# A change to a kernel

A Trainium2 kernel in Tile for eight cores. Each change is traced through the code before it is run; then its result is given, and at the end why.

## The inputs

From the reference program:

~~~python
D_MODEL = 1024
BATCH = 1
SEQ = 1024
DEPTH = 2
D_BRANCH = D_MODEL
S5_GROUP = 16
S5_GROUPS = D_BRANCH // S5_GROUP
S5_STATE = 64
S5_DT_MIN = 1e-3
S5_DT_MAX = 1e-1
POOL_WINDOWS = (2, 4, 8, 16)
POOL_GROUP = D_BRANCH // len(POOL_WINDOWS)
CONV_EXPAND = 2
D_CONV = CONV_EXPAND * D_MODEL
CONV_WIDTH = 3
N_EVEN = (DEPTH + 1) // 2
N_ODD = DEPTH // 2
RMS_EPS = 1e-6
kernel_name = "hybrid_s5_pool_shortconv_trunk"
~~~

The reference program's inputs, by name, type and shape, before any split over the cores:

~~~text
x: bfloat16 [1, 1024, 1024]
norm_g: bfloat16 [2, 1024]
final_g: bfloat16 [1024]
ev_w_in: bfloat16 [1, 1024, 4096]
ev_w_out: bfloat16 [1, 2048, 1024]
s5_a_re: bfloat16 [1, 64, 64]
s5_a_im: bfloat16 [1, 64, 64]
s5_log_dt: bfloat16 [1, 64]
s5_b_re: bfloat16 [1, 64, 64, 16]
s5_b_im: bfloat16 [1, 64, 64, 16]
s5_c_re: bfloat16 [1, 64, 16, 64]
s5_c_im: bfloat16 [1, 64, 16, 64]
s5_d: bfloat16 [1, 1024]
s5_w_glu: bfloat16 [1, 1024, 2048]
s5_b_glu: bfloat16 [1, 2048]
pool_w: bfloat16 [1, 4, 256, 256]
pool_scale: bfloat16 [1, 1024]
sc_w_in: bfloat16 [1, 1024, 8192]
sc_conv_w: bfloat16 [1, 3, 2048]
sc_conv_b: bfloat16 [1, 2048]
sc_w_out: bfloat16 [1, 2048, 1024]
~~~

## The kernel

This version passes the check below. Parts that the changes do not touch are left out, as marked.

~~~python
import math
import numpy as np
import concourse.bass as bass
from concourse import mybir
ACT = mybir.ActivationFunctionType
ALU = mybir.AluOpType
F32 = mybir.dt.float32
BF16 = mybir.dt.bfloat16
G = [list(range(8))]
SH = ("core_a", "core_b", "hbm")
MAGIC = 12582912.0
TWO_PI = 6.283185
T = 8
C = 128
def input_shard_spec():
    return {
        "s5_a_re": (None, SH, None),
        "s5_a_im": (None, SH, None),
        "s5_log_dt": (None, SH),
        "s5_b_re": (None, SH, None, None),
        "s5_b_im": (None, SH, None, None),
        "s5_c_re": (None, SH, None, None),
# ... lines 23 to 27 left out
    }
def _consts(nc):
    ident = np.eye(128, dtype=np.float32)
    f = np.zeros((128, 9 * 4 + C + 32), np.float32)
# ... lines 32 to 52 left out
def kernel(tc, ins, outs):
    nc = tc.nc
    out = outs[0]
    V, S, P, PE = nc.vector, nc.scalar, nc.gpsimd, nc.tensor
    SP = nc.sync
    def gate(dma, on):
        tc.add_manual_dep(
            dma.ins, on.ins.name,
            mybir.DependencyInfo(mybir.DependencyClass.Sync, mybir.DependencyReason.DATA),
            reason="prefetch order",
        )
    k_ident, k_consts, k_windows = _consts(nc)
    pid = nc.partition_id()
    with tc.sbuf_pool(name="keep", bufs=1) as kp, tc.manual_schedule():
        xo = kp.tile([128, 1024], BF16, name="xo")
        SP.dma_start(out=xo[:], in_=ins["x"][0][bass.ds(pid * 128, 128), :])
        vr1 = kp.tile([12, 128], BF16, name="vr1")
        vr2 = kp.tile([26, 128], BF16, name="vr2")
        ld = kp.tile([4, 2], BF16, name="ld")
        identf = kp.tile([128, 256], F32, name="identf")
        S.dma_start(out=identf[:], in_=k_ident[:, :])
        S.dma_start(out=vr1[4:8, :], in_=ins["s5_a_re"][0].rearrange("(q g) p -> q (g p)", g=2))
        S.dma_start(out=vr1[8:12, :], in_=ins["s5_a_im"][0].rearrange("(q g) p -> q (g p)", g=2))
        g0 = kp.tile([128, 1024], BF16, name="g0")
        SP.dma_start(out=g0[:], in_=ins["norm_g"][0:1, :].to_broadcast([128, 1024]))
        SP.dma_start(out=ld[:], in_=ins["s5_log_dt"][0].rearrange("(q g) -> q g", g=2))
        kc = kp.tile([128, 36 + C + 32], F32, name="kc")
        P.dma_start(out=kc[:], in_=k_consts[:, :])
        bri = kp.tile([128, 2, 4, 16], BF16, name="bri")
        cri = kp.tile([128, 2, 2, 64], BF16, name="cri")
        w_in = kp.tile([128, 4, 8, 128], BF16, name="w_in")
        def load_w_in(o):
            return SP.dma_start(
                out=w_in[:, o],
                in_=ins["ev_w_in"][0][:, bass.ds(pid * 128 + o * 1024, 128)].rearrange("(k p) n -> p k n", p=128))
# ... lines 88 to 93 left out
        w_glu = kp.tile([128, 8, 2048], BF16, name="w_glu")
        w_pool = kp.tile([128, 8, 256], BF16, name="w_pool")
        w_out = kp.tile([128, 16, 1024], BF16, name="w_out")
        w_sc = kp.tile([128, 8, 4, 256], BF16, name="w_sc")
        wtab = kp.tile([128, 20], F32, name="wtab")
        xr = kp.tile([128, 2, 512], BF16, name="xr")
        g1 = kp.tile([128, 512], BF16, name="g1")
        fg = kp.tile([128, 512], BF16, name="fg")
        hT = kp.tile([128, 2, 8, 512], BF16, name="hT")
        hTo = kp.tile([128, 2, 512], BF16, name="hTo")
        gas = kp.tile([128, 8, 128], BF16, name="gas")
        gar = kp.tile([128, 8, 128], BF16, name="gar")
        gds = kp.tile([128, 8, 2, 128], BF16, name="gds")
        gdr = kp.tile([128, 8, 2, 128], BF16, name="gdr")
        ys = kp.tile([128, 8, 128], BF16, name="ys")
        yr = kp.tile([128, 8, 128], BF16, name="yr")
        ident = kp.tile([128, 128], BF16, name="ident")
        VA = kp.tile([128, 12], F32, name="VA")
        VB = kp.tile([128, 26], F32, name="VB")
        VH = kp.tile([128, 8], F32, name="VH")
        junk = kp.tile([128, 1024], BF16, name="junk")
        ss = kp.tile([128, 8], F32, name="ss")
        rstd = kp.tile([128, 8], F32, name="rstd")
        rin = kp.tile([128, 4], F32, name="rin")
        mhalf = kp.tile([128, 1], F32, name="mhalf")
        hpi = kp.tile([128, 1], F32, name="hpi")
        h1 = kp.tile([128, 2, 512], F32, name="h1")
        pairm = identf[:, 128:256]
        hT1 = hT[:].rearrange("p a r f -> p (a r f)").rearrange("p (j r f) -> p j r f", j=4, r=8)
        hT2 = hT[:].rearrange("p h r f -> p h (r f)").rearrange("p h (a r f) -> p h a r f", a=2, r=8)
        def hT_rhs(k, th):
            return hT1[:, k // 2, th * 4 : th * 4 + 4, (k % 2) * 128 : (k % 2) * 128 + 128]
        with tc.psum_pool(name="ps", bufs=1) as ps, tc.sbuf_pool(name="s5", bufs=1) as sp:
            bt = sp.tile([128, 2, 8, 4, 32], BF16, name="bt")
            D = sp.tile([128, 2, 9, 4, 32], BF16, name="D")
            KL = sp.tile([128, 8, 32], BF16, name="KL")
            dg = sp.tile([128, 32], BF16, name="dg")
            sv = sp.tile([128, 2, 4, C], BF16, name="sv")
            decay = sp.tile([128, 4, C], F32, name="decay")
            def clear_half(t_):
                for g in range(2):
                    P.memset(t_[64 * g : 64 * g + 64, :, :, :, 16 - 16 * g : 32 - 16 * g].rearrange("p r k q h -> p (r k q) h"), 0.0)
            with tc.collective(replica_groups=G, shared_outs=[hT[:]], sems=4) as cc:
# ... lines 137 to 139 left out
                xs = sp.tile([128, 1024], BF16, name="xs", tag="xs")
# ... lines 141 to 144 left out
                vps = ps.tile([128, 12], BF16, name="vps", tag="wa", bufs=1)
# ... lines 146 to 149 left out
                dt_ = sp.tile([128, 4], F32, name="dt_")
                S.activation(out=dt_[:], in_=VA[:, 0:4], func=ACT.Exp)
                AR, AI = VA[:, 4:8], VA[:, 8:12]
                tps = []
                for j in range(4):
                    xq = slice(256 * j, 256 * j + 256)
                    V.scalar_tensor_tensor(out=xs[:, xq], in0=xo[:, xq], scalar=rstd[:, 0:1], in1=g0[:, xq], op0=ALU.mult, op1=ALU.mult)
                    tp = ps.tile([128, 2, 128], BF16, name="tp%d" % j, tag="by"[j % 2], bufs=2)
# ... lines 158 to 162 left out
                    if j == 1:
                        ldr = sp.tile([128, 4], F32, name="ldr")
                        V.tensor_tensor(out=ldr[:], in0=AR, in1=dt_[:], op=ALU.mult)
                        phi = sp.tile([128, 4], F32, name="phi")
                        V.scalar_tensor_tensor(out=phi[:], in0=AI, scalar=1.0 / (2 * math.pi), in1=dt_[:], op0=ALU.mult, op1=ALU.mult)
                        kk = kc[:, 0:36].rearrange("p (k q) -> p k q", q=4)
                        ek = sp.tile([128, 9, 4], F32, name="ek")
                        V.tensor_tensor(out=ek[:], in0=kk, in1=ldr[:].unsqueeze(1).to_broadcast([128, 9, 4]), op=ALU.mult)
                        S.activation(out=ek[:], in_=ek[:], func=ACT.Exp)
                        ph = sp.tile([128, 36], F32, name="ph")
                        rn = sp.tile([128, 36], F32, name="rn")
# ... lines 174 to 177 left out
                cps = ps.tile([128, 2, 128], BF16, name="cps", tag="wb", bufs=1)
# ... lines 179 to 189 left out
                pabs = sp.tile([128, 36], F32, name="pabs")
                sc = sp.tile([128, 2, 9, 4], F32, name="sc")
# ... lines 192 to 194 left out
                cm = sp.tile([128, 3, 4, 16], BF16, name="cm")
# ... lines 196 to 198 left out
                t4 = sp.tile([128, 8, 4], F32, name="t4")
# ... lines 200 to 203 left out
                chp = sp.tile([128, 4, C], F32, name="chp")
                cha = sp.tile([128, 4, C], F32, name="cha", tag="xd")
                chr_ = sp.tile([128, 4, C], F32, name="chr_", tag="xe")
                V.tensor_tensor(out=chp[:], in0=kc[:, 36 : 36 + C].unsqueeze(1).to_broadcast([128, 4, C]),
                                in1=ph[:, 32:36].unsqueeze(2).to_broadcast([128, 4, C]), op=ALU.mult)
                L = sp.tile([128, 2, 9, 4], F32, name="L")
                V.tensor_tensor(out=L[:, 0], in0=ek[:], in1=sc[:, 1], op=ALU.mult)
                V.tensor_tensor(out=L[:, 1], in0=ek[:], in1=sc[:, 0], op=ALU.mult)
                Lx = sp.tile([128, 2, 9, 4, 16], BF16, name="Lx")
# ... lines 213 to 224 left out
                b4 = sp.tile([128, 4, 4, 16], F32, name="b4")
                bb = sp.tile([128, 2, 4, 16], BF16, name="bb")
# ... lines 227 to 232 left out
                def powers(dst, kn, br_, bi_, nbr):
                    lre, lim = Lx[:, 0, 0:kn], Lx[:, 1, 0:kn]
                    bre = br_.unsqueeze(1).to_broadcast([128, kn, 4, 16])
                    bim = bi_.unsqueeze(1).to_broadcast([128, kn, 4, 16])
                    p = [sp.tile([128, kn, 4, 16], BF16, name="bp%d" % i, tag="bp%d" % i) for i in range(4)]
                    V.tensor_tensor(out=p[0][:], in0=lre, in1=bre, op=ALU.mult)
                    V.tensor_tensor(out=p[1][:], in0=lim, in1=bim, op=ALU.mult)
                    V.tensor_tensor(out=p[2][:], in0=lre, in1=bim, op=ALU.mult)
                    for g in range(2):
                        pr = slice(64 * g, 64 * g + 64)
                        V.tensor_tensor(out=dst[pr, 0, :, :, 16 * g : 16 * g + 16], in0=p[0][pr], in1=p[1][pr], op=ALU.subtract)
                    if nbr is not None:
                        bre = nbr.unsqueeze(1).to_broadcast([128, kn, 4, 16])
                    V.tensor_tensor(out=p[3][:], in0=lim, in1=bre, op=ALU.mult)
                    for g in range(2):
                        pr = slice(64 * g, 64 * g + 64)
                        V.tensor_tensor(out=dst[pr, 1, :, :, 16 * g : 16 * g + 16], in0=p[3][pr], in1=p[2][pr],
                                        op=ALU.add if nbr is None else ALU.subtract)
                powers(bt, 8, bb[:, 0], bb[:, 1], None)
                V.tensor_scalar(out=chr_[:], in0=chp[:], scalar1=MAGIC, scalar2=MAGIC, op0=ALU.add, op1=ALU.subtract)
                V.tensor_tensor(out=chp[:], in0=chp[:], in1=chr_[:], op=ALU.subtract)
                trig = sp.tile([128, 2, 4, C], BF16, name="trig")
# ... lines 255 to 258 left out
                for j in range(4):
                    cc.wait_inc(cc.sems[j], incs[j], acquire=[hT1[:, j]])
            for o in (1, 3):
                gate(load_w_in(o), trig1)
# ... lines 263 to 271 left out
            for k in range(4):
                d = SP.dma_start(out=w_glu[:, 2 * k : 2 * k + 2, :],
                                 in_=ins["s5_w_glu"][0][k * 256 : k * 256 + 256, :].rearrange("(k p) n -> p k n", p=128))
            SP.dma_start(out=w_pool[:], in_=ins["pool_w"][0].rearrange("g (k p) n -> p (g k) n", p=128))
            def proj(tiles, o, ks):
                for k in ks:
                    for th in range(2):
                        PE.matmul(out=tiles[th][:].rearrange("p (r f) -> p r f", r=4), lhsT=w_in[:, o, k, :], rhs=hT_rhs(k, th),
                                  start=(k == 0), stop=(k == 7))
            def pair(nm, tag):
                return [ps.tile([128, 512], F32, name="%s%d" % (nm, th), tag=tag, bufs=2) for th in range(2)]
            lo, hi = range(4), range(4, 8)
            wrm = ps.tile([128, 512], F32, name="wrm", tag="wa", bufs=1)
            for i in range(9):
                PE.matmul(out=wrm[:], lhsT=ident[:], rhs=g0[:, 0:512], start=True, stop=True)
            vps2 = ps.tile([128, 26], BF16, name="vps2", tag="wb", bufs=1)
            WBp = [ps.tile([128, 8, 128], BF16, name="WBp%d" % r, tag=("wa", "wb")[r], bufs=1) for r in range(2)]
            WB = sp.tile([128, 2, 8, 128], BF16, name="WB")
            u = sp.tile([128, 1024], BF16, name="u")
# ... lines 291 to 300 left out
            proj(ua, 0, range(4, 6))
            proj(ub_, 2, range(4, 6))
            for r in range(2):
                for k in range(8):
                    PE.transpose(out=WBp[r][:, k, :], in_=bt[:, r, k].rearrange("p q f -> p (q f)"), identity=ident[:])
                (S.copy if r else V.tensor_copy)(out=WB[:, r], in_=WBp[r][:])
            proj(ua, 0, range(6, 8))
            S.copy(out=u[:, 0:512], in_=ua[0][:])
            V.tensor_copy(out=u[:, 512:1024], in_=ua[1][:])
            V.tensor_scalar(out=dg[:], in0=kc[:, 36 + C :], scalar1=VB[:, 16:17], scalar2=None, op0=ALU.mult)
            proj(ub_, 2, range(6, 8))
            V.tensor_scalar(out=cm[:, 2], in0=cm[:, 0], scalar1=-1.0, scalar2=None, op0=ALU.mult)
            powers(D, 9, cm[:, 0], cm[:, 1], cm[:, 2])
            W = [ps.tile([128, 2, 512], F32, name="W%d" % i, tag=("wa", "wb")[i], bufs=1) for i in range(2)]
            Wb = sp.tile([128, 2, 4, C], BF16, name="Wb", tag="xs")
            for r in range(2):
# ... lines 317 to 321 left out
                V.tensor_copy(out=Wb[:, r, 2:4], in_=W[1][:, :, r * C : r * C + C])
            S.copy(out=decay[:, :, 1:C], in_=ek[:, 8, :].unsqueeze(2).to_broadcast([128, 4, C - 1]))
            klp = ps.tile([128, 8, 32], F32, name="klp", tag="b", bufs=2)
# ... lines 325 to 332 left out
            N = 1024
            ub = sp.tile([128, 16 + N], F32, name="ub", tag="xc")
            pa = sp.tile([128, 16 + N], F32, name="pa", tag="xa")
            pb = sp.tile([128, 16 + N], F32, name="pb", tag="xb")
            for t_ in (ub, pa, pb):
                P.memset(t_[:, 0:16], 0.0)
            wre, wim = Wb[:, 0], Wb[:, 1]
            m = [sp.tile([128, 4, C], BF16, name="m%d" % i, tag="bp%d" % i) for i in range(4)]
            vr = sp.tile([128, 2, 4, C], BF16, name="vr", tag="xd")
            rr = sp.tile([128, 2, 4, C], BF16, name="rr", tag="xe")
# ... lines 343 to 352 left out
            for th in range(2):
                S.copy(out=ub[:, 16 + th * 512 : 528 + th * 512], in_=ub_[th][:])
# ... lines 355 to 361 left out
            V.tensor_tensor(out=sv[:, 1, :, 1:C], in0=m[2][:, :, 0:e], in1=m[3][:, :, 0:e], op=ALU.add)
            def gates(o, view):
                gm = pair("gm%d" % o, "b")
                proj(gm, o, range(8))
                for th in range(2):
                    S.activation(out=view[:, :, th * 64 : th * 64 + 64],
                                 in_=gm[th][:].rearrange("p (s f) -> p s f", s=8), func=ACT.Silu)
            gma = pair("gma", "b")
            proj(gma, 1, lo)
            yp = [ps.tile([128, 4, C], F32, name="yp%d" % b, tag="y", bufs=2) for b in range(2)]
# ... lines 372 to 378 left out
            V.scalar_tensor_tensor(out=pb[:, 16:], in0=pa[:, 14 : 14 + N], scalar=wtab[:, 1:2], in1=pa[:, 16:], op0=ALU.mult, op1=ALU.add)
# ... lines 380 to 397 left out
            proj(gma, 1, hi)
            for th in range(2):
                S.activation(out=gas[:, :, th * 64 : th * 64 + 64],
                             in_=gma[th][:].rearrange("p (s f) -> p s f", s=8), func=ACT.Silu)
            gal = V.tensor_scalar(out=gas[:], in0=gas[:], scalar1=0.5, scalar2=None, op0=ALU.mult)
            gates(3, gds[:, :, 0, :])
            gdl = V.tensor_scalar(out=gds[:, :, 0, :], in0=gds[:, :, 0, :], scalar1=VB[:, 17:18], scalar2=None, op0=ALU.mult)
            def load_w_out(k):
                return SP.dma_start(out=w_out[:, 4 * k : 4 * k + 4, :],
                                    in_=ins["ev_w_out"][0][512 * k : 512 * k + 512, :].rearrange("(k p) n -> p k n", p=128))
            def load_w_sc(o):
                return SP.dma_start(
                    out=w_sc[:, :, o, :],
                    in_=ins["sc_w_in"][0][:, bass.ds(pid * 256 + o * 2048, 256)].rearrange("(k p) n -> p k n", p=128))
            with tc.collective(replica_groups=G, shared_outs=[gar[:], yr[:], gdr[:]], sems=3) as cc:
                incs, trg = [], []
                for i, (d_, s_) in enumerate(((yr, ys), (gar, gas), (gdr, gds))):
# ... lines 415 to 417 left out
                for i, d_ in enumerate((yr, gar, gdr)):
                    cc.wait_inc(cc.sems[i], incs[i], acquire=[d_[:]])
            load_w_out(2)
            gate(load_w_out(3), gal)
# ... lines 422 to 432 left out
        psx = tc.psum_pool(name="psm", bufs=1)
        with tc.sbuf_pool(name="l1", bufs=1) as lp:
            w_so = lp.tile([128, 16, 1024], BF16, name="w_so")
            fs = lp.tile([128, 2, 512], BF16, name="fs")
            halves = (slice(0, 256), slice(256, 512))
            def square(src, i):
                for a in range(2):
                    S.activation(out=junk[:, halves[a]], in_=src[:, halves[a]], func=ACT.Square, accum_out=ss[:, 2 * i + a : 2 * i + a + 1])
            def pair_mean(ps, i, tag, bufs):
                sq = ps.tile([128, 1], F32, name="sq%d" % i, tag=tag, bufs=bufs)
                for a in range(2):
                    PE.matmul(out=sq[:], lhsT=pairm, rhs=ss[:, 2 * i + a : 2 * i + a + 1], start=(a == 0), stop=(a == 1))
                V.tensor_scalar(out=rin[:, i : i + 1], in0=sq[:], scalar1=1e-6, scalar2=None, op0=ALU.add)
                P.tensor_tensor(out=rstd[:, 1 + i : 2 + i], in0=rin[:, i : i + 1], in1=mhalf[:], op=ALU.pow)
            def scale(src, i, gvec, dst):
                for a in range(2):
                    V.scalar_tensor_tensor(out=dst[:, halves[a]], in0=src[:, halves[a]], scalar=rstd[:, 1 + i : 2 + i],
                                           in1=gvec[:, halves[a]], op0=ALU.mult, op1=ALU.mult)
            def residual(dst, psum, res):
                for a in range(2):
                    V.tensor_tensor(out=dst[:, halves[a]], in0=psum[:, halves[a]], in1=res[:, halves[a]], op=ALU.add)
            with psx as ps, tc.sbuf_pool(name="mid", bufs=1) as sp:
                yab = sp.tile([128, 16, 128], BF16, name="yab")
                xs = sp.tile([128, 2, 512], BF16, name="xs")
                op = [ps.tile([128, 512], F32, name="op%d" % h, tag="op%d" % h, bufs=1) for h in range(2)]
                with tc.collective(replica_groups=G, shared_outs=[hT[:]], sems=3) as cc:
                    for ot in range(8):
                        gp = ps.tile([128, 2, 128], F32, name="gp", tag="gp", bufs=2)
# ... lines 461 to 464 left out
                        sg = sp.tile([128, 128], F32, name="sg", tag="sg", bufs=3)
                        S.activation(out=sg[:], in_=gp[:, 1, :], func=ACT.Tanh, bias=VH[:, ot : ot + 1], scale=0.5)
                        t1 = sp.tile([128, 128], F32, name="t1", tag="t1", bufs=3)
# ... lines 468 to 472 left out
                        pp = ps.tile([128, 4, 128], F32, name="pp", tag="pp", bufs=2)
# ... lines 474 to 478 left out
                        V.tensor_tensor(out=yab[:, 8 + 4 * hf : 12 + 4 * hf, :], in0=pp[:], in1=gdr[:, 4 * hf : 4 * hf + 4, 0, :], op=ALU.mult)
                    def oproj(h, k, first, last):
                        for n in range(2):
                            PE.matmul(out=op[h][64 * n : 64 * n + 64, :], lhsT=yab[:, k, h * 64 : h * 64 + 64],
                                      rhs=w_out[:, k, n * 512 : n * 512 + 512], start=first, stop=last)
                    def transposes(h):
                        tp = [ps.tile([128, 2, 128], BF16, name="tp%d" % a, tag="pp", bufs=2) for a in range(2)]
                        for c in range(4):
                            PE.transpose(out=tp[c // 2][:, c % 2, :], in_=xs[:, h, c * 128 : c * 128 + 128], identity=ident[:])
                        S.copy(out=hTo[:, h, 0:256], in_=tp[0][:].rearrange("p k f -> p (k f)"))
                        return V.tensor_copy(out=hTo[:, h, 256:512], in_=tp[1][:].rearrange("p k f -> p (k f)"))
                    def gather(h, a=None):
                        if a is None:
                            return cc.remote_dma_broadcast_einops(
                                hT2[:, h], hTo[:, h].rearrange("p (a f) -> p a f", a=2), remote_sem=cc.sems[2], repeat="R p a f -> S p a R f")
                        return cc.remote_dma_broadcast_einops(
                            hT2[:, h, a], hTo[:, h, 256 * a : 256 * a + 256], remote_sem=cc.sems[a], repeat="R p f -> S p R f")
# ... lines 496 to 508 left out
                    for k in order[12:]:
# ... lines 510 to 512 left out
                    wrm = ps.tile([128, 512], F32, name="wrm2", tag="gp", bufs=2)
                    def warm(n):
                        for i in range(n):
                            PE.matmul(out=wrm[:], lhsT=ident[:], rhs=g0[:, 0:512], start=True, stop=True)
                    warm(4)
                    pair_mean(ps, 1, "sq", 1)
                    scale(h1[:, 1], 1, g1, xs[:, 1])
                    e1 = transposes(1)
                    i1 = gather(1)
                    for a in range(2):
                        cc.wait_inc(cc.sems[a], i0[a], acquire=[hT2[:, 0, a]])
                    cc.wait_inc(cc.sems[2], i1, acquire=[hT[:, 1]])
                for o in (3, 1):
                    gate(load_w_sc(o), e0)
# ... lines 527 to 530 left out
            with tc.psum_pool(name="ps3", bufs=1) as ps, tc.sbuf_pool(name="p4", bufs=1) as sp:
                y2s = sp.tile([128, 2, 2, 8, 64], BF16, name="y2s")
                y2r = sp.tile([128, 2, 2, 8, 64], BF16, name="y2r")
                fr = w_glu[:, 0:4, :].rearrange("p (h a) f -> p h (a f)", h=2)
                vv = [sp.tile([128, 2 + 1024], BF16, name="v%d" % ct) for ct in range(2)]
                for ct in range(2):
                    V.memset(vv[ct][:, 0:2], 0.0)
                fo = [ps.tile([128, 512], F32, name="fo%d" % h, tag="fo%d" % h, bufs=1) for h in range(2)]
                def conv_block(th, ct, hook=(None, None)):
                    v = vv[ct]
                    pt = {}
                    for o in (0, 2, 3, 1):
                        p_ = ps.tile([128, 512], F32, name="p%d" % o, tag="pt", bufs=5)
                        for i, k in enumerate((0, 1, 4, 5, 2, 3, 6, 7)):
                            n, c = k // 4, k % 4
                            PE.matmul(out=p_[:].rearrange("p (r f) -> p r f", r=8), lhsT=w_sc[:, k, o, ct * 128 : ct * 128 + 128],
                                      rhs=hT2[:, th, c // 2, :, (c % 2) * 128 + n * 64 : (c % 2) * 128 + n * 64 + 64], start=(i == 0), stop=(i == 7))
                        pt[o] = p_
                        if o == hook[0]:
                            hook[1]()
                    xin = sp.tile([128, 512], BF16, name="xin", tag="xin", bufs=2)
                    S.copy(out=xin[:], in_=pt[0][:])
                    b0 = 2 + th * 512
                    V.tensor_tensor(out=v[:, b0 : b0 + 512], in0=pt[2][:], in1=xin[:], op=ALU.mult)
                    sg = sp.tile([128, 512], BF16, name="sgl", tag="sgl", bufs=2)
                    S.activation(out=sg[:], in_=pt[3][:], func=ACT.Silu)
                    c0 = sp.tile([128, 512], BF16, name="c0", tag="c0", bufs=2)
                    c1 = sp.tile([128, 512], BF16, name="c1", tag="c1", bufs=2)
                    V.tensor_scalar(out=c0[:], in0=v[:, b0 : b0 + 512], scalar1=VB[:, 22 + ct : 23 + ct], scalar2=VB[:, 24 + ct : 25 + ct], op0=ALU.mult, op1=ALU.add)
                    V.scalar_tensor_tensor(out=c1[:], in0=v[:, b0 - 1 : b0 + 511], scalar=VB[:, 20 + ct : 21 + ct], in1=c0[:], op0=ALU.mult, op1=ALU.add)
                    V.scalar_tensor_tensor(out=c0[:], in0=v[:, b0 - 2 : b0 + 510], scalar=VB[:, 18 + ct : 19 + ct], in1=c1[:], op0=ALU.mult, op1=ALU.add)
                    V.tensor_tensor(out=c0[:], in0=c0[:], in1=sg[:], op=ALU.mult)
                    V.tensor_tensor(out=y2s[:, th, ct].rearrange("p s f -> p (s f)"), in0=pt[1][:], in1=c0[:], op=ALU.mult)
                def out_proj(th, ct):
                    for r in range(8):
                        for n in range(2):
                            PE.matmul(out=fo[th][64 * n : 64 * n + 64, :], lhsT=y2r[:, th, ct, r, :], rhs=w_so[:, 2 * r + ct, n * 512 : n * 512 + 512],
                                      start=(ct == 0 and r == 0), stop=(ct == 1 and r == 7))
                with tc.collective(replica_groups=G, shared_outs=[y2r[:], fr], sems=6) as cc:
                    incs = {}
                    def send(th, ct):
                        i = 2 * th + ct
                        incs[i] = cc.remote_dma_broadcast_einops(
                            y2r[:, th, ct], y2s[:, th, ct], remote_sem=cc.sems[i], rearrange="R p S f -> S p R f")
                    def recv(th, ct):
                        i = 2 * th + ct
                        cc.wait_inc(cc.sems[i], incs[i], acquire=[y2r[:, th, ct]])
                    def finish(th):
                        residual(h1[:, th], fo[th], h1[:, th])
                        square(h1[:, th], 2 + th)
                    def finish2(th):
                        pair_mean(ps, 2 + th, "sq", 1)
                        scale(h1[:, th], 2 + th, fg, fs[:, th])
                        incs[4 + th] = cc.remote_dma_broadcast_einops(
                            fr[:, th].rearrange("p (r f) -> p r f", r=8), fs[:, th], remote_sem=cc.sems[4 + th], repeat="R p f -> S p R f")
                    def store(th):
                        cc.wait_inc(cc.sems[4 + th], incs[4 + th], acquire=[fr[:, th]])
                        for n in range(2):
                            SP.dma_start(out=out[0][th * 512 : th * 512 + 512, n * 512 : n * 512 + 512].rearrange("(r t) f -> t r f", t=64),
                                         in_=fr[64 * n : 64 * n + 64, th].rearrange("p (r f) -> p r f", r=8))
                    conv_block(0, 0)
# ... lines 592 to 601 left out
                    conv_block(1, 1, (0, lambda: finish2(0)))
# ... lines 603 to 612 left out
~~~

## The check

Each version is built for the chip and then run in the instruction-level simulator with its race detector on. The run must end, and the outputs must be finite and agree with the reference within bounds. A version can fail by a data race, a semaphore race, a deadlock, NaN or inf, wrong values, a read of memory that it has not written, or a refusal by the build. The simulator fills memory that was never written with NaN and refuses most reads of bytes that still belong to an earlier tile. Tile gives a tile its slot at its first write; tiles of one tag take their slots in the order in which the code first writes them, while other ready work may be reordered; a deadlock over slots is found when the kernel is built.

## Change 1, to the kernel above

~~~diff
--- before.py
+++ after.py
@@ -204,7 +204,7 @@
                 chp = sp.tile([128, 4, C], F32, name="chp")
                 cha = sp.tile([128, 4, C], F32, name="cha", tag="xd")
                 chr_ = sp.tile([128, 4, C], F32, name="chr_", tag="xe")
-                V.tensor_tensor(out=chp[:], in0=kc[:, 36 : 36 + C].unsqueeze(1).to_broadcast([128, 4, C]),
+                P.tensor_tensor(out=chp[:], in0=kc[:, 36 : 36 + C].unsqueeze(1).to_broadcast([128, 4, C]),
                                 in1=ph[:, 32:36].unsqueeze(2).to_broadcast([128, 4, C]), op=ALU.mult)
                 L = sp.tile([128, 2, 9, 4], F32, name="L")
                 V.tensor_tensor(out=L[:, 0], in0=ek[:], in1=sc[:, 1], op=ALU.mult)
@@ -230,27 +230,32 @@
                 V.tensor_tensor(out=b4[:, 3], in0=fim, in1=bri[:, 0], op=ALU.mult)
                 V.tensor_tensor(out=bb[:, 0], in0=b4[:, 0], in1=b4[:, 1], op=ALU.subtract)
                 V.tensor_tensor(out=bb[:, 1], in0=b4[:, 2], in1=b4[:, 3], op=ALU.add)
-                def powers(dst, kn, br_, bi_, nbr):
+                def products(kn, br_, bi_, nbr, eng, nm):
                     lre, lim = Lx[:, 0, 0:kn], Lx[:, 1, 0:kn]
-                    bre = br_.unsqueeze(1).to_broadcast([128, kn, 4, 16])
-                    bim = bi_.unsqueeze(1).to_broadcast([128, kn, 4, 16])
-                    p = [sp.tile([128, kn, 4, 16], BF16, name="bp%d" % i, tag="bp%d" % i) for i in range(4)]
-                    V.tensor_tensor(out=p[0][:], in0=lre, in1=bre, op=ALU.mult)
-                    V.tensor_tensor(out=p[1][:], in0=lim, in1=bim, op=ALU.mult)
-                    V.tensor_tensor(out=p[2][:], in0=lre, in1=bim, op=ALU.mult)
+                    bre, bim, nre = (b_.unsqueeze(1).to_broadcast([128, kn, 4, 16]) for b_ in (br_, bi_, nbr))
+                    def prod(i, a, b):
+                        p_ = sp.tile([128, kn, 4, 16], BF16, name=nm + str(i), tag=nm + str(i))
+                        eng.tensor_tensor(out=p_[:], in0=a, in1=b, op=ALU.mult)
+                        return p_
+                    return prod, lre, lim, bre, bim, nre
+                def spread(dst, r, a, b, op, eng):
                     for g in range(2):
                         pr = slice(64 * g, 64 * g + 64)
-                        V.tensor_tensor(out=dst[pr, 0, :, :, 16 * g : 16 * g + 16], in0=p[0][pr], in1=p[1][pr], op=ALU.subtract)
-                    if nbr is not None:
-                        bre = nbr.unsqueeze(1).to_broadcast([128, kn, 4, 16])
-                    V.tensor_tensor(out=p[3][:], in0=lim, in1=bre, op=ALU.mult)
-                    for g in range(2):
-                        pr = slice(64 * g, 64 * g + 64)
-                        V.tensor_tensor(out=dst[pr, 1, :, :, 16 * g : 16 * g + 16], in0=p[3][pr], in1=p[2][pr],
-                                        op=ALU.add if nbr is None else ALU.subtract)
-                powers(bt, 8, bb[:, 0], bb[:, 1], None)
+                        eng.tensor_tensor(out=dst[pr, r, :, :, 16 * g : 16 * g + 16], in0=a[pr], in1=b[pr], op=op)
+                P.tensor_scalar(out=cm[:, 2], in0=cm[:, 0], scalar1=-1.0, scalar2=None, op0=ALU.mult)
+                prod, lre, lim, bre, bim, nre = products(9, cm[:, 0], cm[:, 1], cm[:, 2], P, "dp")
+                dp2 = prod(2, lre, bim)
+                dp3 = prod(3, lim, nre)
+                prod, lre, lim, bre, bim, _ = products(8, bb[:, 0], bb[:, 1], bb[:, 0], V, "bp")
+                bp0 = prod(0, lre, bre)
+                bp1 = prod(1, lim, bim)
+                bp2 = prod(2, lre, bim)
+                spread(bt, 0, bp0, bp1, ALU.subtract, V)
+                bp3 = prod(3, lim, bre)
+                spread(bt, 1, bp2, bp3, ALU.add, V)
                 V.tensor_scalar(out=chr_[:], in0=chp[:], scalar1=MAGIC, scalar2=MAGIC, op0=ALU.add, op1=ALU.subtract)
-                V.tensor_tensor(out=chp[:], in0=chp[:], in1=chr_[:], op=ALU.subtract)
+                P.tensor_tensor(out=chp[:], in0=chp[:], in1=chr_[:], op=ALU.subtract)
+                spread(D, 1, dp3, dp2, ALU.subtract, P)
                 trig = sp.tile([128, 2, 4, C], BF16, name="trig")
                 sinT, cosT = trig[:, 0], trig[:, 1]
                 S.activation(out=cha[:], in_=chp[:], func=ACT.Abs)
@@ -258,8 +263,6 @@
                 S.activation(out=sinT, in_=chp[:], func=ACT.Sin, scale=TWO_PI)
                 for j in range(4):
                     cc.wait_inc(cc.sems[j], incs[j], acquire=[hT1[:, j]])
-            for o in (1, 3):
-                gate(load_w_in(o), trig1)
             for i, (d_, s_) in enumerate((
                 (vr2[0:16, :], ins["s5_b_glu"][0].rearrange("(k p) -> k p", p=128)),
                 (vr2[16:17, :], ins["s5_d"][:, :]),
@@ -269,6 +272,8 @@
                 (wtab[:], k_windows[bass.ds(pid, 1), :, :].rearrange("o p n -> (o p) n")),
             )):
                 SP.dma_start(out=d_, in_=s_)
+            for o in (1, 3):
+                gate(load_w_in(o), trig1)
             for k in range(4):
                 d = SP.dma_start(out=w_glu[:, 2 * k : 2 * k + 2, :],
                                  in_=ins["s5_w_glu"][0][k * 256 : k * 256 + 256, :].rearrange("(k p) n -> p k n", p=128))
@@ -282,7 +287,7 @@
                 return [ps.tile([128, 512], F32, name="%s%d" % (nm, th), tag=tag, bufs=2) for th in range(2)]
             lo, hi = range(4), range(4, 8)
             wrm = ps.tile([128, 512], F32, name="wrm", tag="wa", bufs=1)
-            for i in range(9):
+            for i in range(4):
                 PE.matmul(out=wrm[:], lhsT=ident[:], rhs=g0[:, 0:512], start=True, stop=True)
             vps2 = ps.tile([128, 26], BF16, name="vps2", tag="wb", bufs=1)
             WBp = [ps.tile([128, 8, 128], BF16, name="WBp%d" % r, tag=("wa", "wb")[r], bufs=1) for r in range(2)]
@@ -298,19 +303,26 @@
             PE.transpose(out=vps2[:], in_=vr2[:], identity=ident[0:26, 0:26])
             S.copy(out=VB[:], in_=vps2[:])
             S.activation(out=VH[:], in_=vps2[:, 8:16], func=ACT.Copy, scale=0.5)
-            proj(ua, 0, range(4, 6))
-            proj(ub_, 2, range(4, 6))
+            proj(ua, 0, range(4, 8))
             for r in range(2):
                 for k in range(8):
                     PE.transpose(out=WBp[r][:, k, :], in_=bt[:, r, k].rearrange("p q f -> p (q f)"), identity=ident[:])
-                (S.copy if r else V.tensor_copy)(out=WB[:, r], in_=WBp[r][:])
-            proj(ua, 0, range(6, 8))
-            S.copy(out=u[:, 0:512], in_=ua[0][:])
-            V.tensor_copy(out=u[:, 512:1024], in_=ua[1][:])
+            for th in range(2):
+                S.copy(out=u[:, 512 * th : 512 * th + 512], in_=ua[th][:])
+            V.tensor_copy(out=WB[:, 0], in_=WBp[0][:])
+            S.copy(out=WB[:, 1], in_=WBp[1][:])
             V.tensor_scalar(out=dg[:], in0=kc[:, 36 + C :], scalar1=VB[:, 16:17], scalar2=None, op0=ALU.mult)
-            proj(ub_, 2, range(6, 8))
-            V.tensor_scalar(out=cm[:, 2], in0=cm[:, 0], scalar1=-1.0, scalar2=None, op0=ALU.mult)
-            powers(D, 9, cm[:, 0], cm[:, 1], cm[:, 2])
+            prod, lre, lim, bre, bim, _ = products(9, cm[:, 0], cm[:, 1], cm[:, 2], V, "bp")
+            bp0 = prod(0, lre, bre)
+            bp1 = prod(1, lim, bim)
+            spread(D, 0, bp0, bp1, ALU.subtract, V)
+            proj(ub_, 2, range(4, 6))
+            N = 1024
+            ub = sp.tile([128, 16 + N], F32, name="ub", tag="xc")
+            pa = sp.tile([128, 16 + N], F32, name="pa", tag="xa")
+            pb = sp.tile([128, 16 + N], F32, name="pb", tag="xb")
+            for t_ in (ub, pa, pb):
+                P.memset(t_[:, 0:16], 0.0)
             W = [ps.tile([128, 2, 512], F32, name="W%d" % i, tag=("wa", "wb")[i], bufs=1) for i in range(2)]
             Wb = sp.tile([128, 2, 4, C], BF16, name="Wb", tag="xs")
             for r in range(2):
@@ -319,8 +331,11 @@
                         PE.matmul(out=W[q // 2][:, q % 2, r * C : r * C + C], lhsT=WB[32 * q : 32 * q + 32, r, T - 1 - t, :],
                                   rhs=uv[32 * q : 32 * q + 32, :, t], start=(t == 0), stop=(t == T - 1))
                 S.copy(out=Wb[:, r, 0:2], in_=W[0][:, :, r * C : r * C + C])
-                V.tensor_copy(out=Wb[:, r, 2:4], in_=W[1][:, :, r * C : r * C + C])
+                S.copy(out=Wb[:, r, 2:4], in_=W[1][:, :, r * C : r * C + C])
             S.copy(out=decay[:, :, 1:C], in_=ek[:, 8, :].unsqueeze(2).to_broadcast([128, 4, C - 1]))
+            proj(ub_, 2, range(6, 8))
+            for th in range(2):
+                S.copy(out=ub[:, 16 + th * 512 : 528 + th * 512], in_=ub_[th][:])
             klp = ps.tile([128, 8, 32], F32, name="klp", tag="b", bufs=2)
             for r in range(2):
                 for q in range(4):
@@ -330,12 +345,6 @@
                 qs = slice(32 * q, 32 * q + 32)
                 PE.matmul(out=klp[qs, 0, :], lhsT=ident[qs, qs], rhs=dg[qs, :], start=False, stop=True, skip_group_check=True)
             S.copy(out=KL[:], in_=klp[:])
-            N = 1024
-            ub = sp.tile([128, 16 + N], F32, name="ub", tag="xc")
-            pa = sp.tile([128, 16 + N], F32, name="pa", tag="xa")
-            pb = sp.tile([128, 16 + N], F32, name="pb", tag="xb")
-            for t_ in (ub, pa, pb):
-                P.memset(t_[:, 0:16], 0.0)
             wre, wim = Wb[:, 0], Wb[:, 1]
             m = [sp.tile([128, 4, C], BF16, name="m%d" % i, tag="bp%d" % i) for i in range(4)]
             vr = sp.tile([128, 2, 4, C], BF16, name="vr", tag="xd")
@@ -350,8 +359,6 @@
                 V.tensor_tensor_scan(out=rr[:, r].rearrange("p q c -> p (q c)"),
                                      data0=decay[:].rearrange("p q c -> p (q c)"), data1=vr[:, r].rearrange("p q c -> p (q c)"),
                                      initial=0.0, op0=ALU.mult, op1=ALU.add)
-            for th in range(2):
-                S.copy(out=ub[:, 16 + th * 512 : 528 + th * 512], in_=ub_[th][:])
             P.tensor_tensor(out=pa[:, 16:], in0=ub[:, 16:], in1=ub[:, 15 : 15 + N], op=ALU.add)
             e = C - 1
             V.tensor_tensor(out=m[0][:], in0=cosT, in1=rr[:, 0], op=ALU.mult)
@@ -368,6 +375,10 @@
                                  in_=gm[th][:].rearrange("p (s f) -> p s f", s=8), func=ACT.Silu)
             gma = pair("gma", "b")
             proj(gma, 1, lo)
+            proj(gma, 1, hi)
+            for th in range(2):
+                S.activation(out=gas[:, :, th * 64 : th * 64 + 64],
+                             in_=gma[th][:].rearrange("p (s f) -> p s f", s=8), func=ACT.Silu)
             yp = [ps.tile([128, 4, C], F32, name="yp%d" % b, tag="y", bufs=2) for b in range(2)]
             for b in range(2):
                 for k in range(4 * b + 4):
@@ -376,6 +387,7 @@
                         qs = slice(32 * q, 32 * q + 32)
                         PE.matmul(out=yp[b][qs, t0 - 4 * b : 4, :], lhsT=KL[qs, k, :], rhs=uT[qs, t0 - k : 4 * b + 4 - k, :],
                                   start=(k == 0), stop=False, skip_group_check=True)
+            gal = V.tensor_scalar(out=gas[:], in0=gas[:], scalar1=0.5, scalar2=None, op0=ALU.mult)
             V.scalar_tensor_tensor(out=pb[:, 16:], in0=pa[:, 14 : 14 + N], scalar=wtab[:, 1:2], in1=pa[:, 16:], op0=ALU.mult, op1=ALU.add)
             V.scalar_tensor_tensor(out=pa[:, 16:], in0=pb[:, 12 : 12 + N], scalar=wtab[:, 2:3], in1=pb[:, 16:], op0=ALU.mult, op1=ALU.add)
             V.scalar_tensor_tensor(out=pb[:, 16:], in0=pa[:, 8 : 8 + N], scalar=wtab[:, 3:4], in1=pa[:, 16:], op0=ALU.mult, op1=ALU.add)
@@ -395,11 +407,6 @@
                     gel = S.activation(
                         out=ys[:, :, h * 64 : h * 64 + 64].rearrange("p s (j t) -> p t s j", t=T)[:, 4 * b : 4 * b + 4],
                         in_=yp[b][:, :, h * 64 : h * 64 + 64].rearrange("p t (s j) -> p t s j", j=8), func=ACT.Gelu_apprx_tanh)
-            proj(gma, 1, hi)
-            for th in range(2):
-                S.activation(out=gas[:, :, th * 64 : th * 64 + 64],
-                             in_=gma[th][:].rearrange("p (s f) -> p s f", s=8), func=ACT.Silu)
-            gal = V.tensor_scalar(out=gas[:], in0=gas[:], scalar1=0.5, scalar2=None, op0=ALU.mult)
             gates(3, gds[:, :, 0, :])
             gdl = V.tensor_scalar(out=gds[:, :, 0, :], in0=gds[:, :, 0, :], scalar1=VB[:, 17:18], scalar2=None, op0=ALU.mult)
             def load_w_out(k):
@@ -411,14 +418,14 @@
                     in_=ins["sc_w_in"][0][:, bass.ds(pid * 256 + o * 2048, 256)].rearrange("(k p) n -> p k n", p=128))
             with tc.collective(replica_groups=G, shared_outs=[gar[:], yr[:], gdr[:]], sems=3) as cc:
                 incs, trg = [], []
-                for i, (d_, s_) in enumerate(((yr, ys), (gar, gas), (gdr, gds))):
+                for i, (d_, s_) in enumerate(((gar, gas), (yr, ys), (gdr, gds))):
                     pat = "R p S a f -> S p R a f" if i == 2 else "R p S f -> S p R f"
                     incs.append(cc.remote_dma_broadcast_einops(d_[:], s_[:], remote_sem=cc.sems[i], rearrange=pat))
                     trg.append(cc.last_trigger)
-                for i, d_ in enumerate((yr, gar, gdr)):
+                for i, d_ in enumerate((gar, yr, gdr)):
                     cc.wait_inc(cc.sems[i], incs[i], acquire=[d_[:]])
             load_w_out(2)
-            gate(load_w_out(3), gal)
+            gate(load_w_out(3), gel)
             gate(load_w_out(0), gdl)
             load_w_out(1)
             for h in range(2):
@@ -451,13 +458,48 @@
             def residual(dst, psum, res):
                 for a in range(2):
                     V.tensor_tensor(out=dst[:, halves[a]], in0=psum[:, halves[a]], in1=res[:, halves[a]], op=ALU.add)
-            with psx as ps, tc.sbuf_pool(name="mid", bufs=1) as sp:
+            with psx as ps, tc.sbuf_pool(name="mid", bufs=1) as sp, tc.sbuf_pool(name="p4", bufs=1) as sp4:
                 yab = sp.tile([128, 16, 128], BF16, name="yab")
                 xs = sp.tile([128, 2, 512], BF16, name="xs")
-                op = [ps.tile([128, 512], F32, name="op%d" % h, tag="op%d" % h, bufs=1) for h in range(2)]
+                op = [ps.tile([128, 512], F32, name="op%d" % h, tag="fo%d" % h, bufs=1) for h in range(2)]
+                y2s = sp4.tile([128, 2, 2, 8, 64], BF16, name="y2s")
+                y2r = sp4.tile([128, 2, 2, 8, 64], BF16, name="y2r")
+                fr = w_glu[:, 0:4, :].rearrange("p (h a) f -> p h (a f)", h=2)
+                vv = [sp4.tile([128, 2 + 1024], BF16, name="v%d" % ct) for ct in range(2)]
+                for ct in range(2):
+                    V.memset(vv[ct][:, 0:2], 0.0)
+                def conv_block(th, ct, hook={}):
+                    v = vv[ct]
+                    pt = {}
+                    for o in (0, 2, 3, 1):
+                        p_ = ps.tile([128, 512], F32, name="p%d" % o, tag="pt", bufs=5)
+                        for i, k in enumerate((0, 1, 4, 5, 2, 3, 6, 7)):
+                            n, c = k // 4, k % 4
+                            PE.matmul(out=p_[:].rearrange("p (r f) -> p r f", r=8), lhsT=w_sc[:, k, o, ct * 128 : ct * 128 + 128],
+                                      rhs=hT2[:, th, c // 2, :, (c % 2) * 128 + n * 64 : (c % 2) * 128 + n * 64 + 64], start=(i == 0), stop=(i == 7))
+                        pt[o] = p_
+                        hook.get(o, int)()
+                    xin = sp4.tile([128, 512], BF16, name="xin", tag="xin", bufs=2)
+                    S.copy(out=xin[:], in_=pt[0][:])
+                    b0 = 2 + th * 512
+                    V.tensor_tensor(out=v[:, b0 : b0 + 512], in0=pt[2][:], in1=xin[:], op=ALU.mult)
+                    sg = sp4.tile([128, 512], BF16, name="sgl", tag="sgl", bufs=2)
+                    S.activation(out=sg[:], in_=pt[3][:], func=ACT.Silu)
+                    c0 = sp4.tile([128, 512], BF16, name="c0", tag="c0", bufs=2)
+                    c1 = sp4.tile([128, 512], BF16, name="c1", tag="c1", bufs=2)
+                    V.tensor_scalar(out=c0[:], in0=v[:, b0 : b0 + 512], scalar1=VB[:, 22 + ct : 23 + ct], scalar2=VB[:, 24 + ct : 25 + ct], op0=ALU.mult, op1=ALU.add)
+                    V.scalar_tensor_tensor(out=c1[:], in0=v[:, b0 - 1 : b0 + 511], scalar=VB[:, 20 + ct : 21 + ct], in1=c0[:], op0=ALU.mult, op1=ALU.add)
+                    V.scalar_tensor_tensor(out=c0[:], in0=v[:, b0 - 2 : b0 + 510], scalar=VB[:, 18 + ct : 19 + ct], in1=c1[:], op0=ALU.mult, op1=ALU.add)
+                    V.tensor_tensor(out=c0[:], in0=c0[:], in1=sg[:], op=ALU.mult)
+                    V.tensor_tensor(out=y2s[:, th, ct].rearrange("p s f -> p (s f)"), in0=pt[1][:], in1=c0[:], op=ALU.mult)
+                def out_proj(th, ct):
+                    for r in range(8):
+                        for n in range(2):
+                            PE.matmul(out=fo[th][64 * n : 64 * n + 64, :], lhsT=y2r[:, th, ct, r, :], rhs=w_so[:, 2 * r + ct, n * 512 : n * 512 + 512],
+                                      start=(ct == 0 and r == 0), stop=(ct == 1 and r == 7))
                 with tc.collective(replica_groups=G, shared_outs=[hT[:]], sems=3) as cc:
                     for ot in range(8):
-                        gp = ps.tile([128, 2, 128], F32, name="gp", tag="gp", bufs=2)
+                        gp = ps.tile([128, 2, 128], F32, name="gp", tag="pt", bufs=5)
                         for s in (1, 0):
                             for k in range(8):
                                 PE.matmul(out=gp[:, s, :], lhsT=w_glu[:, k, s * 1024 + ot * 128 : s * 1024 + ot * 128 + 128],
@@ -470,7 +512,7 @@
                         if ot < 5 or ot > 6:
                             continue
                         hf = ot - 5
-                        pp = ps.tile([128, 4, 128], F32, name="pp", tag="pp", bufs=2)
+                        pp = ps.tile([128, 4, 128], F32, name="pp", tag="pt", bufs=5)
                         for i in range(4):
                             o2 = 4 * hf + i
                             for kt in range(2):
@@ -482,7 +524,7 @@
                             PE.matmul(out=op[h][64 * n : 64 * n + 64, :], lhsT=yab[:, k, h * 64 : h * 64 + 64],
                                       rhs=w_out[:, k, n * 512 : n * 512 + 512], start=first, stop=last)
                     def transposes(h):
-                        tp = [ps.tile([128, 2, 128], BF16, name="tp%d" % a, tag="pp", bufs=2) for a in range(2)]
+                        tp = [ps.tile([128, 2, 128], BF16, name="tp%d" % a, tag="pt", bufs=5) for a in range(2)]
                         for c in range(4):
                             PE.transpose(out=tp[c // 2][:, c % 2, :], in_=xs[:, h, c * 128 : c * 128 + 128], identity=ident[:])
                         S.copy(out=hTo[:, h, 0:256], in_=tp[0][:].rearrange("p k f -> p (k f)"))
@@ -510,62 +552,30 @@
                         oproj(1, k, False, k == 7)
                     residual(h1[:, 1], op[1], xr[:, 1])
                     square(h1[:, 1], 1)
-                    wrm = ps.tile([128, 512], F32, name="wrm2", tag="gp", bufs=2)
+                    wrm = ps.tile([128, 512], F32, name="wrm2", tag="pt", bufs=5)
                     def warm(n):
                         for i in range(n):
                             PE.matmul(out=wrm[:], lhsT=ident[:], rhs=g0[:, 0:512], start=True, stop=True)
-                    warm(4)
-                    pair_mean(ps, 1, "sq", 1)
-                    scale(h1[:, 1], 1, g1, xs[:, 1])
-                    e1 = transposes(1)
-                    i1 = gather(1)
+                    warm(10)
+                    def second_half():
+                        pair_mean(ps, 1, "sq", 1)
+                        scale(h1[:, 1], 1, g1, xs[:, 1])
+                    ev = {}
+                    def second_send():
+                        ev[1] = transposes(1)
+                        ev["i"] = gather(1)
                     for a in range(2):
                         cc.wait_inc(cc.sems[a], i0[a], acquire=[hT2[:, 0, a]])
-                    cc.wait_inc(cc.sems[2], i1, acquire=[hT[:, 1]])
+                    conv_block(0, 0, {0: second_half, 2: second_send})
+                    cc.wait_inc(cc.sems[2], ev["i"], acquire=[hT[:, 1]])
+                    e1 = ev[1]
                 for o in (3, 1):
                     gate(load_w_sc(o), e0)
                 for k in range(4):
                     d = SP.dma_start(out=w_so[:, 4 * k : 4 * k + 4, :],
                                      in_=ins["sc_w_out"][0][512 * k : 512 * k + 512, :].rearrange("(k p) n -> p k n", p=128))
                     gate(d, e1)
-            with tc.psum_pool(name="ps3", bufs=1) as ps, tc.sbuf_pool(name="p4", bufs=1) as sp:
-                y2s = sp.tile([128, 2, 2, 8, 64], BF16, name="y2s")
-                y2r = sp.tile([128, 2, 2, 8, 64], BF16, name="y2r")
-                fr = w_glu[:, 0:4, :].rearrange("p (h a) f -> p h (a f)", h=2)
-                vv = [sp.tile([128, 2 + 1024], BF16, name="v%d" % ct) for ct in range(2)]
-                for ct in range(2):
-                    V.memset(vv[ct][:, 0:2], 0.0)
                 fo = [ps.tile([128, 512], F32, name="fo%d" % h, tag="fo%d" % h, bufs=1) for h in range(2)]
-                def conv_block(th, ct, hook=(None, None)):
-                    v = vv[ct]
-                    pt = {}
-                    for o in (0, 2, 3, 1):
-                        p_ = ps.tile([128, 512], F32, name="p%d" % o, tag="pt", bufs=5)
-                        for i, k in enumerate((0, 1, 4, 5, 2, 3, 6, 7)):
-                            n, c = k // 4, k % 4
-                            PE.matmul(out=p_[:].rearrange("p (r f) -> p r f", r=8), lhsT=w_sc[:, k, o, ct * 128 : ct * 128 + 128],
-                                      rhs=hT2[:, th, c // 2, :, (c % 2) * 128 + n * 64 : (c % 2) * 128 + n * 64 + 64], start=(i == 0), stop=(i == 7))
-                        pt[o] = p_
-                        if o == hook[0]:
-                            hook[1]()
-                    xin = sp.tile([128, 512], BF16, name="xin", tag="xin", bufs=2)
-                    S.copy(out=xin[:], in_=pt[0][:])
-                    b0 = 2 + th * 512
-                    V.tensor_tensor(out=v[:, b0 : b0 + 512], in0=pt[2][:], in1=xin[:], op=ALU.mult)
-                    sg = sp.tile([128, 512], BF16, name="sgl", tag="sgl", bufs=2)
-                    S.activation(out=sg[:], in_=pt[3][:], func=ACT.Silu)
-                    c0 = sp.tile([128, 512], BF16, name="c0", tag="c0", bufs=2)
-                    c1 = sp.tile([128, 512], BF16, name="c1", tag="c1", bufs=2)
-                    V.tensor_scalar(out=c0[:], in0=v[:, b0 : b0 + 512], scalar1=VB[:, 22 + ct : 23 + ct], scalar2=VB[:, 24 + ct : 25 + ct], op0=ALU.mult, op1=ALU.add)
-                    V.scalar_tensor_tensor(out=c1[:], in0=v[:, b0 - 1 : b0 + 511], scalar=VB[:, 20 + ct : 21 + ct], in1=c0[:], op0=ALU.mult, op1=ALU.add)
-                    V.scalar_tensor_tensor(out=c0[:], in0=v[:, b0 - 2 : b0 + 510], scalar=VB[:, 18 + ct : 19 + ct], in1=c1[:], op0=ALU.mult, op1=ALU.add)
-                    V.tensor_tensor(out=c0[:], in0=c0[:], in1=sg[:], op=ALU.mult)
-                    V.tensor_tensor(out=y2s[:, th, ct].rearrange("p s f -> p (s f)"), in0=pt[1][:], in1=c0[:], op=ALU.mult)
-                def out_proj(th, ct):
-                    for r in range(8):
-                        for n in range(2):
-                            PE.matmul(out=fo[th][64 * n : 64 * n + 64, :], lhsT=y2r[:, th, ct, r, :], rhs=w_so[:, 2 * r + ct, n * 512 : n * 512 + 512],
-                                      start=(ct == 0 and r == 0), stop=(ct == 1 and r == 7))
                 with tc.collective(replica_groups=G, shared_outs=[y2r[:], fr], sems=6) as cc:
                     incs = {}
                     def send(th, ct):
@@ -588,7 +598,6 @@
                         for n in range(2):
                             SP.dma_start(out=out[0][th * 512 : th * 512 + 512, n * 512 : n * 512 + 512].rearrange("(r t) f -> t r f", t=64),
                                          in_=fr[64 * n : 64 * n + 64, th].rearrange("p (r f) -> p r f", r=8))
-                    conv_block(0, 0)
                     send(0, 0)
                     conv_block(0, 1)
                     send(0, 1)
@@ -599,7 +608,7 @@
                     out_proj(0, 0)
                     out_proj(0, 1)
                     finish(0)
-                    conv_block(1, 1, (0, lambda: finish2(0)))
+                    conv_block(1, 1, {0: lambda: finish2(0)})
                     send(1, 1)
                     recv(1, 0)
                     out_proj(1, 0)
~~~

### Trace

1. Hunks in diff order.
 - `chp` product moves from V to P.
 - `powers` is split into `products`/`spread`. `cm[:, 2]` moves earlier onto P, and tags `dp2`, `dp3` are new. `spread(D, 1, ...)` runs on P.
 - `load_w_in(1)` and `load_w_in(3)` move behind the small SP loads.
 - The `wrm` loop goes from 9 to 4.
 - `proj`, the `u`/`WB` copies, `D[:, 0]`, the `ub` tiles and copies, and the `gas` activations are reordered.
 - Collective order becomes gar, yr, gdr, and the `load_w_out(3)` gate becomes `gel`.
 - Pool `p4` opens beside `mid`. PSUM tags become fo0, fo1, pt (5) and sq.
 - `conv_block(0, 0)` moves into the hT collective, with hooks `second_half` and `second_send`.
 - Pool `ps3` disappears, and `fo` comes from the same pool as `op`.

2. Are the new P operands legal? `chp`, `chr_`, `kc`, `ph`, `cm`, `Lx`, `dp2`, `dp3` and `D` are all SBUF tiles, and the Trainium skill bars GpSimd from PSUM. Each `spread` keeps `pr` equal on `dst`, `a` and `b`: partitions 0 to 63, then 64 to 127. Each Q7 core therefore reads only its own partitions. Tile orders V's `chr_` against P's `chp`. Nothing is illegal here.

3. Is the algebra kept? For `bt`, row 0 is bp0 - bp1 and row 1 is bp2 + bp3, with bp3 = lim*bre. The old code gave p[3] + p[2], the same sum. For `D`, row 0 is bp0 - bp1 and row 1 is dp3 - dp2, with dp3 = lim*nre. The old code gave p[3] - p[2] with `nbr`. `cm[:, 2]` is written before `dp3` reads it. The values agree.

4. Do the slots of tags bp, dp and xs still turn over? `bp0` and `bp1` serve bt (8 powers), then D (9), then `m`. Each earlier tile's `spread` is emitted before the next first write. dp2 and dp3 are used once each, at 9*4*16*2 = 1152 bytes. This closes.

5. Early PSUM. `wa` and `wb` are 2 banks each because of `W`, with b at 2 and y at 2, so 8 in all. `gma` takes tag b behind `klp`, whose only reader, the `KL` copy, is emitted earlier. `gates(3)` takes b after both `gas` activations. `ub_` is read before `yp`. The tag lines of `ua` and `ub_` are left out. Moving their readers earlier likely frees their slots sooner.

6. Second collective. The send tuple (gar, yr, gdr) matches the wait tuple, both indexed by i, so sems 0, 1 and 2 stay paired. `gel` and `gdl` both exist before use. No mismatch arises.

7. Late PSUM: fo0 1, fo1 1, pt 5, sq 1, which is 8 banks. Does pt turn over inside `conv_block(0, 0)`? The first-write order is wrm2, p0, p2, tp0, tp1, p3, p1. wrm2 has only PE writes, so p3 can take its slot. tp0 and tp1 are read by `S.copy` and `V.tensor_copy` in `transposes`, before p3, so a free slot exists for p1. Even if p1 were placed over p0, p0's reader is `xin` on ScalarE, which needs only p0 and can go ahead. No cycle is visible.

8. SBUF with `mid` and `p4` both open, in bytes per partition.
 - keep: w_in 8192, w_glu 32768, w_pool 4096, w_out 32768, w_sc 16384 and hT 16384 make 110592. Nine tiles of 2048 add 18432. gds, gdr and h1 add 12288. identf, g1 and fg add 3072. The rest adds about 2850, giving about 147230.
 - l1: 32768 + 2048, giving about 182050.
 - mid: yab 4096, xs 2048, sg 1536 and t1 1536, giving about 191270.
 - p4: y2s 4096, y2r 4096, vv about 4160, and xin, sgl, c0 and c1 at 2048 each, giving about 211810.
 The usable space is about 208 KiB, about 212,800. The printed tiles fit by about 1 KiB, though lines 468 to 472 are left out. No overflow is shown.

9. What does `conv_block(0, 0)` read at its new place? It reads `hT2[:, 0]`, and both waits on `cc.sems[a]` with `acquire=[hT2[:, 0, a]]` stand before the call. `gather(1)` sends into `hT2[:, 1]`, the other half, from `hTo[:, 1]`. The sems[2] wait follows `second_send`, so `ev["i"]` exists. All ranks send half 0 before waiting for it. The activation side is ordered.

10. The same matmuls take `lhsT=w_sc[:, k, o, ct * 128 : ct * 128 + 128]` for o in (0, 2, 3, 1). Who writes `w_sc[:, :, 3, :]` and `w_sc[:, :, 1, :]` before this? `load_w_sc(o)` writes `w_sc[:, :, o, :]`. The printed calls are `for o in (3, 1): gate(load_w_sc(o), e0)`, and the diff leaves them as context after the `with tc.collective` block, hence after the `conv_block(0, 0)` call. In the kernel above, `conv_block(0, 0)` came in the later `p4` block, after both loads. The change moved the reader and left the writers.

11. Does anything restore the order? Tile derives dependencies from program order: a read traced before a write is a write-after-read. The loads would therefore be held until the matmuls have read, not the reverse. The gate on `e0` only makes the load wait for the `transposes(0)` copy and does not place it before the matmul.
 First trip, o = 0: depends on an earlier load, on lines left out. Second, o = 2: the same. Third, o = 3, k = 0: `w_sc[:, 0, 3, 0:128]` has no printed writer yet. Last, o = 1, k = 7: `w_sc[:, 7, 1, 0:128]`, likewise. Lines 422 to 432 could hold loads of 0 and 2; a load of 3 or 1 there would make the printed loop a duplicate. `w_sc` lives in `keep` with its own bytes, so the read meets never-written memory, filled with NaN.

12. Remaining places. `fo` follows `op` in fo0 and fo1 after `residual` has read both. `out_proj` uses `fo` only after its definition. `fr` overlays `w_glu` after the GLU matmuls. `w_so` loads keep their gate on `e1`, now `ev[1]`. These close.

13. Weighing: the `w_sc` read for o = 3 is certain on every schedule, since no ordering can put the later loads first. The SBUF margin is thin but not shown to be exceeded, and would be a build refusal if a left-out tile exceeded it. The forecast is a read of never-written memory at the p3 matmuls; NaN spreading through `sg` and `y2s` is the nearest alternative way for the same fault to be reported.

Verdict before the run: it reads memory that it has not written, or goes out of bounds (chance of passing: 6 in 100).

### Result

The version read memory that it had not written, or went out of bounds.

~~~text
concourse.bass_interp.WorkerFailure: Worker process crashed during simulation: 1 (exit code 1), 2 (exit code 1), 3 (exit code 1), 4 (exit code 1), 5 (exit code 1), 6 (exit code 1), 7 (exit code 1), 8 (exit code 1)
Worker 1 raised RuntimeError: Attempt to read data for sbuf tensor w_sc_132 (id: 19) accessed memory that's uninitialized
(The other workers' errors are in this exception's `raised`, and on stderr.)
~~~

## Trying a fix

Steps 10 and 11 hold: the uninitialized `w_sc` in the message, which names no slice, is the `lhsT` of `conv_block(0, 0)` for o = 3 and 1. A repair must trace `gate(load_w_sc(o), e0)` before that call; directly before it keeps the early block and the gate.

~~~diff
--- before.py
+++ after.py
@@ -567,9 +567,9 @@
                     for a in range(2):
                         cc.wait_inc(cc.sems[a], i0[a], acquire=[hT2[:, 0, a]])
+                    for o in (3, 1):
+                        gate(load_w_sc(o), e0)
                     conv_block(0, 0, {0: second_half, 2: second_send})
                     cc.wait_inc(cc.sems[2], ev["i"], acquire=[hT[:, 1]])
                     e1 = ev[1]
-                for o in (3, 1):
-                    gate(load_w_sc(o), e0)
                 for k in range(4):
                     d = SP.dma_start(out=w_so[:, 4 * k : 4 * k + 4, :],
~~~

With both loads traced first, the p3 and p1 matmuls wait for their data. No tile or byte is added. `e0` is likely assigned beside `i0`, on left-out lines before this place; the gate makes the loads wait for it, and no cycle appears. The o = 0 and o = 2 loads likely stand on left-out lines. What remains is a fault that the early crash hid, such as a race in the later collective. Chance of passing: 84 in 100.

The patched version passed the check.

The run confirms that both loads suffice when traced before the call, and that `e0` exists there, which the forecast guessed from left-out lines; the patched version was not run on a chip. The patch cures the fault and keeps the early `conv_block(0, 0)`, the gate and the hooks. It gives up no part of the change. No other printed reader of `w_sc` stands before its load.

## Why change 1 failed

Tile builds dependencies from accesses in program order: a load written after a matmul that reads the same bytes is a write-after-read and is held behind it. This rests on Tile's tracking and on the place of the two statements in the code; a gate adds a wait to the load and supplies no data to an earlier reader. In the original kernel the call stood in the later `p4` block, after the loop, and that placement was the protection.

A chip would be harmed: the matmuls would take whatever bytes SBUF held in place of the weights and give wrong results (not run).

The trace in hindsight. The forecast was right; steps 10 and 11 decided it. Step 2 is false: "Each Q7 core therefore reads only its own partitions". Pool cores are counted from the operand's start partition, so in `spread` at start 64 core 0 takes partition 64, which core 4 wrote in the full-range `dp2` and `dp3` products. Whether a wait separates them is not printed, and the patched version leaves those lines alone. Step 11's place for the loads of 0 and 2 is a guess at left-out lines. Step 12's claim that `residual` has read both `op` tiles rests on left-out lines for `op[0]`. The result settles the space doubt of step 8: the version built and reached simulation.

To carry over. When a block is moved earlier to overlap with other work, list each slice it reads, here every `o` of `w_sc`, and check that the load or other write that fills it is written before the new call, since a gate delays the instruction it is put on and supplies no data to an earlier reader.
